# A change to a kernel

A Trainium2 kernel in raw Bass. Each change is traced through the code before it is run; then its result is given, and at the end why.

## The inputs

From the reference program:

~~~python
D_MODEL = 1024
BATCH = 1
SEQ = 128
DEPTH = 2
DEC_BATCH = 1
DEC_SEQ = 512
PAST_LEN = 128
GRID_W = 64
ROPE_BASE = 10000.0
EPS = 1e-6
Q_BLOCK = 128
DA_HEADS = 4
DA_DH = 64
DA_OUT = DA_HEADS * 2 * DA_DH
MLA_HEADS = 8
MLA_Q_RANK = 256
MLA_KV_RANK = 128
MLA_NOPE = 64
MLA_ROPE = 32
MLA_V = 64
MLA_OUT = MLA_HEADS * MLA_V
SWA_HEADS = 8
SWA_KV_HEADS = 2
SWA_DH = 64
WINDOW = 128
W_BLOCK = 128
SWA_OUT = SWA_HEADS * SWA_DH
IN_SIZES = (DA_OUT, DA_OUT, DA_OUT, MLA_Q_RANK, MLA_KV_RANK, MLA_ROPE,
            SWA_HEADS * SWA_DH, SWA_KV_HEADS * SWA_DH, SWA_KV_HEADS * SWA_DH)
IN_COLS = 3 * DA_OUT + MLA_Q_RANK + MLA_KV_RANK + MLA_ROPE + SWA_HEADS * SWA_DH + 2 * SWA_KV_HEADS * SWA_DH
N_EXPERTS = 16
EXPERT_FF = 1024
CAPACITY_FACTOR = 2
kernel_name = 'hybrid_flow_prefix_diffmla_swa_ec'
~~~

The reference program's inputs, by name, type and shape:

~~~text
x_prompt: float32 [1, 128, 1024]
x_sample: float32 [1, 512, 1024]
cache_da_k: float32 [1, 2, 128, 4, 128]
cache_da_v: float32 [1, 2, 128, 4, 128]
cache_mla_ckv: float32 [1, 2, 128, 128]
cache_mla_krope: float32 [1, 2, 128, 32]
cache_swa_k: float32 [1, 2, 128, 2, 64]
cache_swa_v: float32 [1, 2, 128, 2, 64]
c: float32 [1, 1024]
c_ctx: float32 [1024]
w_ada: float32 [2, 1024, 6144]
b_ada: float32 [2, 6144]
norm1: float32 [2, 1024]
norm2: float32 [2, 1024]
w_in: float32 [2, 1024, 2720]
da_lq1: float32 [2, 64]
da_lk1: float32 [2, 64]
da_lq2: float32 [2, 64]
da_lk2: float32 [2, 64]
da_subln: float32 [2, 128]
mla_q_norm: float32 [2, 256]
mla_w_qb: float32 [2, 256, 768]
mla_kv_norm: float32 [2, 128]
mla_w_kvb: float32 [2, 128, 1024]
swa_sink: float32 [2, 8]
w_gate: float32 [2, 1024, 3072]
w_br_da: float32 [2, 512, 1024]
w_br_mla: float32 [2, 512, 1024]
w_br_swa: float32 [2, 512, 1024]
w_o: float32 [2, 1024, 1024]
w_router: float32 [2, 1024, 16]
w_ff1: float32 [2, 16, 1024, 1024]
w_ff3: float32 [2, 16, 1024, 1024]
w_ff2: float32 [2, 16, 1024, 1024]
final_norm: float32 [1024]
~~~

## The kernel

This version passes the check below. Parts that the changes do not touch are left out, as marked.

~~~python
import math
from contextlib import ExitStack
import numpy as np
import concourse.bass as bass
from concourse import mybir
FP32 = mybir.dt.float32
FP32R = mybir.dt.float32r
ALU = mybir.AluOpType
ACT = mybir.ActivationFunctionType
AX = mybir.AxisListType
P = 128
D = 1024
KT = D // P
DEPTH = 2
NLAT, NPR, NCTX = 512, 128, 128
# ... lines 16 to 18 left out
LT = NLAT // P
# ... lines 20 to 34 left out
NE, FF = 16, 1024
CAP_L, CAP_P = 2 * NLAT // NE, 2 * NPR // NE
CAP = CAP_L + CAP_P
PAIRS = NE // 2
SLOTS_P = NE * CAP_P
NEG = -1.0e30
RING = 6
HALF = 4
# ... lines 43 to 117 left out
PAIR_CHUNKS = 2 * 12
# ... lines 119 to 122 left out
def _turns(parts):
    at, out = 0, {}
    for name, n in parts:
        out[name] = at
# ... lines 127 to 133 stand in the diff
    ("mla_heads", MLA_N + 3 * MH), ("mla_out", 16), ("sw_q", 4), ("sw_k", 1), ("sw_rot", 5), ("sw_v", TT),
    ("sw_s", SW_N), ("sw_out", 16), ("o", 8), ("norm2", 1), ("router", 1), ("gather_p", 2),
    ("pairs", 0)])
MM["combine_p"] = _mm_dense + PAIRS * PAIR_MM
# ... lines 138 to 140 left out
TR, _t_dense = _turns([
    ("cols", 1), ("ada", 1), ("da_ctx", 1), ("da_new", 1), ("da", DA_N + TT), ("mla_ctx", 1), ("mla_new", 1),
    ("mla", MLA_N + TT), ("sw_ctx", 1), ("sw_new", 1), ("sw", SW_N + TT), ("h_tok", TT), ("aff", 1),
    ("pos", 1), ("hot_p", 1), ("pairs", 0)])
T_LAYER = _t_dense + PAIRS * PAIR_T
OO, _o_dense = _turns([("da", DA_N), ("mla", MLA_N), ("sw", SW_N), ("pairs", 0)])
# ... lines 147 to 149 left out
AF0, AF1, BF0, BF1, AO, BO = range(6)
UNITS = 2
SPLITS = 4
UK = HALF // UNITS
# ... lines 154 to 160 stand in the diff
    h, t = divmod(i, TT)
    return MM["mla_heads"] + 3 + h * (TT + 3) + t + (3 if t >= 2 and h < MH - 1 else 0)
def mla_prep(h):
# ... lines 164 to 188 left out
def build(nc, a):
    ctx = ExitStack()
    with ctx:
        place = {}
        def sb(name, shape):
            cols_ = int(np.prod(shape[1:]))
            t = nc.alloc_sbuf_tensor_at(name, shape, FP32, offset=arena_at + place["end"])
            place[name] = arena_at + place["end"]
            place["end"] += (cols_ * 4 + 31) // 32 * 32
            assert place["end"] <= ARENA * 4, place["end"]
            return t
        def rounded(name, host, at, shape):
            return nc.alloc_sbuf_tensor_at(name, shape, FP32R, offset=place[host] + 4 * at)
        ARENA = 53184
        arena_at = (nc.sbuf_base + 31) // 32 * 32
        ctx.enter_context(nc.sbuf_tensor("arena", [P, ARENA], FP32))
        place["end"] = 0
        def sem(name):
            return ctx.enter_context(nc.semaphore(name))
        ring = [sb(f"ring{i}", [P, HALF, 512]) for i in range(RING)]
# ... lines 209 to 212 left out
        SCRATCH = 15872
        scratch = sb("scratch", [P, SCRATCH])
        pt = sb("pt", [P, 2, T])
        tmp = [sb(f"tmp{i}", [P, T]) for i in range(3)]
        rstd = tmp_r = sb("rstd", [P, T])
        const = sb("const", [P, CONST_COLS])
        rows = sb("rows", [NROWS, P])
# ... lines 220 to 226 stand in the diff
        ctx_in = sb("ctx_in", [P, 352])
        new_out = sb("new_out", [P, 512])
        stat = sb("stat", [P, 64])
        wr = sb("wr", [P, KT, NE])
        pos_t = sb("pos_t", [P, TT, NE])
        aff = sb("aff", [P, TT, NE])
        def c_(name, rows_=slice(0, P)):
# ... lines 234 to 238 left out
        def view(at, *shape):
            n = int(np.prod(shape))
            assert at + n <= SCRATCH, (at, shape)
            v = scratch[:, at:at + n]
            if len(shape) == 1:
                return v
            if len(shape) == 2:
                return v.rearrange("p (a b) -> p a b", b=shape[1])
            return v.rearrange("p (a b c) -> p a b c", b=shape[1], c=shape[2])
        ident = c_("ident")
        ones = c_("ones")
        da_q, da_k = view(0, 4, T), view(2560, 4, KEYS)
        da_v = view(5632, KEY_TILES, 512)
        da_o = view(8704, 2, 512)
        da_p = [[view(9728 + (2 * i + m) * T, T) for m in range(2)] for i in range(2)]
        da_ctx = view(9728, 512)
        cq, ckv = view(0, 2, T), view(1280, KEYS)
        ml_v = view(2048, KEY_TILES, 512)
        ml_q = [view(5120 + i * T, T) for i in range(2)]
        ml_k = [view(6400 + i * KEYS, KEYS) for i in range(2)]
        ml_otok = view(7936, TT, 512)
        ml_p = [view(10496 + i * T, T) for i in range(2)]
        ml_o = view(2048, 4, T)
        sw_q, sw_kraw = view(0, 4, T), view(2560, KEYS)
        sw_k = view(3328, 2, KEYS)
# ... lines 264 to 270 stand in the diff
        w_hi = [rounded(f"w_hi{i}", "h", i * UK * 512, [P, UK, 512]) for i in range(SPLITS)]
        x_hi = [rounded("xa_hi", "scratch", 6144, [P, KT, CAP]), rounded("xb_hi", "scratch", 7424, [P, KT, P])]
        x_lo = [rounded("xa_lo", "scratch", 6784, [P, KT, CAP]), rounded("xb_lo", "scratch", 8448, [P, KT, P])]
# ... lines 274 to 284 stand in the diff
        ROWS_OF = (CAP, P)
        LAT_OF = (slice(0, CAP_L), slice(P - CAP_L, P))
        PR_OF = (slice(CAP_L, CAP), slice(0, CAP_P))
        aff_e, work_e, mask_e = view(9472, T), view(10112, T), view(10752, T)
        cum_e = view(11392, T)
        ones_e, top8 = view(12032, T), view(12672, 8)
        mm = [ctx.enter_context(nc.psum_tensor(f"mm{i}", [P, 1024], FP32)) for i in range(2)]
        tp = ctx.enter_context(nc.psum_tensor("tp", [P, 1024], FP32))
        oo = [ctx.enter_context(nc.psum_tensor(f"oo{i}", [P, 512], FP32)) for i in range(2)]
        slot_in = [sem(f"slot{i}_in") for i in range(RING)]
        chunks_free = sem("chunks_free")
        mm_full = [sem(f"mm{i}_full") for i in range(2)]
        mm_empty = [sem(f"mm{i}_empty") for i in range(2)]
        t_full, t_empty = sem("t_full"), sem("t_empty")
        o_full = [sem(f"o{i}_full") for i in range(2)]
        o_empty = [sem(f"o{i}_empty") for i in range(2)]
        const_in, x_in = sem("const_in"), sem("x_in")
        small_in, ctx_kin, ctx_vin, sw_vin, wr_in = (sem("small_in"), sem("ctx_kin"), sem("ctx_vin"),
                                                     sem("sw_vin"), sem("wr_in"))
        small_free, layer_free = sem("small_free"), sem("layer_free")
        cols_ready, silu_e, silu_ready, mod_ready = (sem("cols_ready"), sem("silu_e"), sem("silu_ready"),
                                                     sem("mod_ready"))
        lam_e, lam_e_done = sem("lam_e"), sem("lam_e_done")
        sq_ready, sq_used, var_ready, r0_ready = sem("sq_ready"), sem("sq_used"), sem("var_ready"), sem("r0_ready")
        scaled, h_ready = sem("scaled"), sem("h_ready")
        da_roped, da_kctx_sent, nm_ready, p_mixed = (sem("da_roped"), sem("da_ctx_done"), sem("nm_ready"),
                                                     sem("p_mixed"))
        new_ready, new_sent, v_sent = sem("new_ready"), sem("new_sent"), sem("v_sent")
        ss_ready, o_ready = sem("ss_ready"), sem("o_ready")
        rs_ln, rs_done = sem("rs_ln"), sem("rs_done")
        e_ready, merged_ready = sem("e_ready"), sem("merged_ready")
        c_normed, kr_ready, mq_roped = sem("c_normed"), sem("kr_ready"), sem("mq_roped")
        sw_kready, sw_roped = sem("sw_kready"), sem("sw_roped")
        sink_in, sink_e = sem("sink_in"), sem("sink_e")
        x_ready = sem("x_ready")
        lg_ready, lg_e, aff_ready, pos_ready = sem("lg_ready"), sem("lg_e"), sem("aff_ready"), sem("pos_ready")
        hotp_ready, hot_ready, hotw_ready = sem("hotp_ready"), sem("hot_ready"), sem("hotw_ready")
        xhi_ready, xe_ready = sem("xhi_ready"), sem("xe_ready")
# ... lines 323 to 328 stand in the diff
            n = l * MM_USES[j % 2] + j // 2 + 1
            return n if e is None else n + e * (PAIR_MM // 2)
        def t_count(l, j, e):
# ... lines 332 to 336 left out
        def wait_mm_full(eng, l, j, e=None):
            eng.wait_ge(mm_full[j % 2], mm_count(l, j, e))
        def wait_mm_empty(eng, l, j, e=None):
            eng.wait_ge(mm_empty[j % 2], mm_count(l, j, e))
        def wait_mm_read(eng, l, j, e=None):
            eng.wait_ge(mm_empty[j % 2], mm_count(l, j, e) + 1)
        def wait_t_full(eng, l, j, e=None):
            eng.wait_ge(t_full, t_count(l, j, e))
        def wait_t_empty(eng, l, j, e=None):
            eng.wait_ge(t_empty, t_count(l, j, e))
        def wait_t_read(eng, l, j, e=None):
            eng.wait_ge(t_empty, t_count(l, j, e) + 1)
        def wait_o_full(eng, l, j, e=None):
            eng.wait_ge(o_full[j % 2], o_count(l, j, e))
        def wait_o_empty(eng, l, j, e=None):
            eng.wait_ge(o_empty[j % 2], o_count(l, j, e))
        def chunk_use(l, i, e=None):
# ... lines 354 to 359 stand in the diff
            sp.dma_start(const[:, :], a["const"]).then_inc(const_in, 16)
            sp.dma_start(tok[:, 0:LT, :], a["x_sample"][0].rearrange("(t p) c -> p t c", p=P)).then_inc(x_in, 16)
            sp.dma_start(tok[:, PRT, :], a["x_prompt"][0]).then_inc(x_in, 16)
# ... lines 363 to 378 left out
            with sp.Fori(0, DEPTH) as l:
# ... lines 380 to 414 left out
                with sp.Fori(0, PAIRS) as e:
# ... lines 416 to 418 left out
                    for half, blocks in ((0, hidden), (1, hidden), (0, out), (1, out)):
                        for w, c0 in blocks:
                            for k0 in (0, HALF):
                                sp.wait_ge(chunks_free, l * LAYER_CHUNKS + e * PAIR_CHUNKS + (i + 1))
                                sp.dma_start(ring[i % RING][:, :, :],
                                             a[w][l, 2 * e + half, k0 * P:(k0 + HALF) * P, c0:c0 + 512]
                                             .rearrange("(k p) c -> p k c", p=P)).then_inc(slot_in[i % RING], 16)
                                i += 1
            sp.wait_ge(y_ready, 2)
            sp.dma_start(a["y_sample"][0].rearrange("(t p) c -> p t c", p=P), tok[:, 0:LT, :]).then_inc(y_sent, 16)
            sp.dma_start(a["y_prompt"][0], tok[:, PRT, :]).then_inc(y_sent, 16)
            sp.wait_ge(y_sent, 32)
            sp.wait_ge(new_sent, DEPTH * NEW_STORES * 16)
            sp.wait_ge(v_sent, DEPTH * 2 * 16)
        @block.gpsimd
        def _(pool):
            pool.sem_inc(chunks_free, RING)
            pool.sem_inc(small_free, 1)
            for s in (*mm_empty, t_empty, *o_empty, w_used):
                pool.sem_inc(s, 1)
            pool.sem_inc(ye_stored, 32)
            with pool.Fori(0, DEPTH) as l:
# ... lines 441 to 448 stand in the diff
                consumed(MM["da_out"] + 7, 3)
                consumed(MM["da_out"] + 15, 3)
                consumed(MM["mla_in"] + 3, 2)
                consumed(mla_prep(MH - 1) + 2, 2)
# ... lines 453 to 455 left out
                consumed(MM["sw_v"] + TT - 1, 2)
                consumed(MM["sw_out"] + 7, 3)
                consumed(MM["sw_out"] + 15, 3)
                consumed(MM["o"] + 3, 2)
# ... lines 460 to 466 stand in the diff
            pe.wait_ge(const_in, 16)
            pe.wait_ge(x_in, 32)
            for t in range(TT):
                pe.wait_ge(t_empty, t + 1)
                for k in range(KT):
                    last = pe.transpose(tp[:, k * P:(k + 1) * P], tok[:, t, k * P:(k + 1) * P], ident)
                last.then_inc(t_full, 1)
# ... lines 474 to 479 left out
            def norm_sum(l, turn, sq0, used0, tiles):
                wait_mm_empty(pe, l, turn)
# ... lines 482 to 487 left out
            def wait_chunks(l, i, n, e=None):
                for c in range(i, i + n):
                    pe.wait_ge(slot_in[c % RING], 16 * chunk_use(l, c, e))
            def weight(i, k, c0, c1):
                return ring[(i + k // HALF) % RING][:, k % HALF, c0:c1]
            def branch_out(l, chunk, turn, o_t):
                for m in range(KT):
# ... lines 495 to 497 left out
                    m0 = (m % 4) * P
# ... lines 499 to 535 left out
            def turn_outputs(l, j, o_tok, ready, n):
# ... lines 537 to 540 left out
                last.then_inc(t_full, 1)
# ... lines 542 to 551 left out
            with pe.Fori(0, DEPTH) as l:
                pe.wait_ge(small_in, l * SMALL_LOADS * 16 + SMALL_LOADS * 16)
                wait_t_empty(pe, l, TR["cols"])
                pe.transpose(tp[:, 0:NROWS], rows[:, :], ident[0:NROWS, 0:NROWS]).then_inc(t_full, 1)
# ... lines 556 to 567 stand in the diff
                pe.sem_inc(pe_waited, 1)
                for m in range(48):
                    last = pe.transpose(tp[:, 2 * m:2 * m + 2], ada_row[0:2, m * P:(m + 1) * P], ident[0:2, 0:2])
                last.then_inc(t_full, 1)
                norm_sum(l, MM["norm1"], 0, 0, KT)
                pe.wait_ge(ctx_kin, l * 64 + 64)
                wait_t_empty(pe, l, TR["da_ctx"])
                for m in range(4):
                    last = pe.transpose(tp[:, m * P:(m + 1) * P], da_ctx[:, m * P:(m + 1) * P], ident)
                last.then_inc(t_full, 1)
                pe.wait_ge(h_ready, l * 2 + 1)
                c = FIRST["in"]
                for name, cc in (("da_q", c), ("da_k", c + 2)):
                    wait_chunks(l, cc, 2)
                    for m in range(4):
                        j = MM[name] + m
                        wait_mm_empty(pe, l, j)
                        product(mm[j % 2], lambda k: weight(cc, k, m * P, (m + 1) * P), lambda k: h[:, k, :], KT)\
                            .then_inc(mm_full[j % 2], 1)
# ... lines 587 to 808 left out
                for g in range(2):
# ... lines 810 to 815 left out
                    last.then_inc(mm_full[j % 2], 1)
# ... lines 817 to 820 left out
                last.then_inc(t_full, 1)
                def gather(turn, g, e, of):
                    if g == 0:
                        pe.wait_ge(hot_ready, l * PAIRS + of + 1)
                    wait_mm_empty(pe, l, turn, e)
                    for k in range(4):
                        for t in range(LT):
                            last = pe.matmul(mm[turn % 2][:, k * P:(k + 1) * P],
                                             tok[:, t, (4 * g + k) * P:(4 * g + k + 1) * P],
# ... lines 830 to 843 stand in the diff
                    j = job_turn(q, last_pair)
                    out = mm[j % 2]
# ... lines 846 to 852 stand in the diff
                            for i, (a_, b_) in enumerate(((hi, w_lo), (lo, w_hi), (hi, w_hi))):
                                last = pe.matmul(out[0:rows_, bank:bank + 512], a_[:, k, 0:rows_],
# ... lines 855 to 860 stand in the diff
                    pe.wait_ge(hid_ready, (l * PAIRS + e) * 4 + (q + 1))
                    wait_t_empty(pe, l, turn, e)
                    for k in range(4):
# ... lines 864 to 875 stand in the diff
                    job(BF1, e, last_pair)
                    wait_t_read(pe, l, t0 + 1, e)
                    job(AO, e, last_pair)
                    turn_hidden(BF0, t0 + 2, e)
                    if not last_pair:
                        gather(m0 + G0, 0, e, e + 1)
                    turn_hidden(BF1, t0 + 3, e)
                    if not last_pair:
# ... lines 884 to 907 stand in the diff
                for k in range(KT):
                    for g in range(2):
                        last = pe.matmul(mm[j % 2][:, k * P:(k + 1) * P], ye_ptok[:, g, k * P:(k + 1) * P],
                                         hotw_pt[:, g, :], start=(g == 0), stop=(g == 1))
                last.then_inc(mm_full[j % 2], 1)
            norm_sum(DEPTH, 0, 0, 0, KT)
            pe.wait_ge(h_ready, DEPTH * 2 + 1)
            for t in range(TT):
# ... lines 916 to 918 left out
                last.then_inc(t_full, 1)
        @block.scalar
        def _(act):
            def copy(out, in_, scale=1.0):
                return act.activation(out, in_, ACT.Copy, scale=scale)
# ... lines 924 to 939 left out
            def gates(l, turn):
                for m in range(KT):
# ... lines 942 to 945 left out
                    act.activation(tmp[m % 2][:, :], mm[j % 2][:, 0:T], ACT.Exp, scale=-1.0).then_inc(mm_empty[j % 2], 1)
            def exps(l, i0, i, j, out, width, sum_at):
                act.wait_ge(nm_ready, l * NM_LAYER + (i0 + i + 1))
                wait_mm_full(act, l, j)
                act.activation(out, mm[j % 2][:, 0:width], ACT.Exp, bias=stat[:, sum_at:sum_at + 1],
                               accum_out=stat[:, sum_at + 16:sum_at + 17])
            with act.Fori(0, DEPTH) as l:
                act.wait_ge(cols_ready, l + 1)
                lo, hi = ROWS["c"][0], ROWS["c_ctx"][1]
# ... lines 955 to 961 stand in the diff
                act.wait_ge(x_ready, l * 2 + 1)
                squares(l, KT, 0, 0, lambda k: x[:, k, :])
                first_rstd(l, 0)
                shifts(l, 0, 0)
                wait_t_full(act, l, TR["da_ctx"])
                copy(da_k[:, :, NLAT:T], tp[:, 0:512].rearrange("p (m t) -> p m t", m=4)).then_inc(t_empty, 1)
                for m in range(4):
                    j = MM["da_q"] + m
                    wait_mm_full(act, l, j)
                    copy(da_q[:, m, :], mm[j % 2][:, 0:T], DH ** -0.5).then_inc(mm_empty[j % 2], 1)
                for m in range(4):
# ... lines 973 to 975 left out
                    copy(da_k[:, m, T:KEYS], mm[j % 2][:, NLAT:T]).then_inc(mm_empty[j % 2], 1)
                for t in range(TT):
                    j = MM["da_v"] + t
                    wait_mm_full(act, l, j)
                    copy(da_v[:, t if t < LT else PRT + 1, :], mm[j % 2][:, 0:512]).then_inc(mm_empty[j % 2], 1)
# ... lines 981 to 993 left out
                def keep_squares(i):
                    o = OO["da"] + i
                    wait_o_full(act, l, o)
                    act.activation(rstd[:, 0:P], oo[o % 2][:, 0:P], ACT.Square,
                                   accum_out=stat[:, 32 + i % 8:33 + i % 8])
# ... lines 999 to 1136 left out
                for t in range(TT):
                    wait_t_full(act, l, TR["h_tok"] + t)
                    copy(tok[:, t, :], tp[:, :]).then_inc(t_empty, 1)
                for g in range(2):
                    j = MM["gather_p"] + g
                    wait_mm_full(act, l, j)
                    copy(xe_p[:, 4 * g:4 * g + 4, :],
                         mm[j % 2][:, :].rearrange("p (k s) -> p k s", k=4)).then_inc(mm_empty[j % 2], 1)
                wait_t_full(act, l, TR["hot_p"])
                copy(hotw_pt.rearrange("p g s -> p (g s)"), tp[:, 0:2 * P]).then_inc(t_empty, 1)
                def hi_of_chunk(n, e, last_pair=False):
                    i = N_DENSE + n
                    for u in range(UNITS):
                        m = UNITS * n + u
                        p = m - SPLITS
                        if p >= 0:
# ... lines 1153 to 1159 stand in the diff
                            .then_inc(w_hi_ready, 1)
                def hi_of_tokens(turn, g, e):
                    wait_mm_full(act, l, turn, e)
                    v = mm[turn % 2][:, 0:512].rearrange("p (k s) -> p k s", k=4)
                    copy(x_hi[0][:, 4 * g:4 * g + 4, LAT_OF[0]], v[:, :, 0:CAP_L])
                    copy(x_hi[1][:, 4 * g:4 * g + 4, LAT_OF[1]], v[:, :, CAP_L:]).then_inc(xhi_ready, 1)
# ... lines 1166 to 1170 left out
                def silu(q, e, last_pair):
                    j = job_turn(q, last_pair)
                    rows_ = ROWS_OF[q // 2]
# ... lines 1174 to 1176 left out
                def hi_of_hidden(q, turn, e):
                    rows_ = ROWS_OF[q // 2]
                    n = q % 2
                    wait_t_full(act, l, turn, e)
                    copy(hid_hi[:, 4 * n:4 * n + 4, 0:rows_],
                         tp[:, 0:512].rearrange("p (k s) -> p k s", k=4)[:, :, 0:rows_]).then_inc(hid_hi_ready, 1)
                def outputs(q, e, last_pair):
                    half = q - AO
                    j = job_turn(q, last_pair)
                    wait_mm_full(act, l, j, e)
# ... lines 1187 to 1208 stand in the diff
                        if n == 17:
                            silu(BF1, e, last_pair)
                        if n == 21:
                            outputs(AO, e, last_pair)
                            hi_of_hidden(BF0, t0 + 2, e)
                            if not last_pair:
                                hi_of_tokens(m0 + G0, 0, e)
                            hi_of_hidden(BF1, t0 + 3, e)
# ... lines 1217 to 1234 stand in the diff
                act.wait_ge(ye_stored, 32 * PAIRS * l + (32 * PAIRS + 32))
                act.dma_start(ye_ptok, a["ye_pr"].rearrange("e s c -> (e s) c").rearrange("(g p) c -> p g c", p=P))\
                    .then_inc(ye_back, 16)
# ... lines 1238 to 1240 left out
            for t in range(TT):
                wait_t_full(act, DEPTH, t)
                copy(tok[:, t, :], tp[:, :]).then_inc(t_empty, 1)
            act.drain()
            act.sem_inc(y_ready, 2)
        @block.vector
        def _(dve):
            def tt(out, in0, in1, op):
                return dve.tensor_tensor(out, in0, in1, op)
            def ts(out, in0, s1, op0, s2=None, op1=None):
                if op1 is None:
                    return dve.tensor_scalar(out, in0, s1, None, op0)
                return dve.tensor_scalar(out, in0, s1, s2, op0, op1)
            def stt(out, in0, s, in1, op0, op1):
                return dve.scalar_tensor_tensor(out=out, in0=in0, scalar=s, in1=in1, op0=op0, op1=op1)
# ... lines 1256 to 1304 left out
            def turn_probs(l, j, i, n):
                wait_t_full(dve, l, j)
                dve.tensor_copy(pt[:, i % 2, 0:n * P], tp[:, 0:n * P]).then_inc(t_empty, 1)
            for t in range(TT):
                dve.wait_ge(t_full, t + 1)
                dve.tensor_copy(x[:, :, t * P:(t + 1) * P],
                                tp[:, :].rearrange("p (k t) -> p k t", k=KT)).then_inc(t_empty, 1)
            dve.memset(ctx_in[:, :], 0.0)
            dve.drain()
            dve.sem_inc(x_ready, 1)
            dve.sem_inc(layer_free, 1)
            with dve.Fori(0, DEPTH) as l:
                wait_t_full(dve, l, TR["cols"])
                dve.tensor_copy(cols[:, :], tp[:, 0:NROWS])
                dve.drain()
                dve.sem_inc(t_empty, 1)
                dve.sem_inc(cols_ready, 1)
                dve.wait_ge(silu_e, l + 1)
                ts(silu_t[:, :], silu_t[:, :], 1.0, ALU.add)
                dve.drain()
                dve.reciprocal(silu_t[:, :], silu_t[:, :])
# ... lines 1326 to 1333 stand in the diff
                dve.tensor_reduce(lam[:, 0:2], bc[:, 0:4 * DH].rearrange("p (g d) -> p g d", g=2)[:, :, 0:DH],
                                  AX.X, ALU.add).then_inc(lam_e, 1)
                dve.wait_ge(lam_e_done, l + 1)
                tt(lam[:, 4:5], lam[:, 3:4], lam[:, 2:3], ALU.subtract)
# ... lines 1338 to 1343 stand in the diff
                   cols[:, b0:b0 + 48].unsqueeze(2).to_broadcast([P, 48, 2]), ALU.add).then_inc(t_empty, 1)
                dve.drain()
                for n, name in enumerate(("norm1", "norm2")):
# ... lines 1347 to 1554 left out
                def f(v):
                    return v.bitcast(FP32)
                def select(of):
                    for half in range(2):
                        last = tt(hot[:, :, half, :], c_("iota").unsqueeze(1).to_broadcast([P, LT, CAP_L]),
                                  pos_t[:, 0:LT, bass.ds(2 * of + half, 1)].to_broadcast([P, LT, CAP_L]),
                                  ALU.is_equal)
                    last.then_inc(hot_ready, 1)
                def weigh(of):
                    for half in range(2):
# ... lines 1565 to 1577 stand in the diff
                    for half in range(2):
                        cs = LAT_OF[half]
                        last = tt(x_lo[half][:, 4 * g:4 * g + 4, cs], v[:, :, half * CAP_L:(half + 1) * CAP_L],
                                  f(x_hi[half][:, 4 * g:4 * g + 4, cs]), ALU.subtract)
                    last.then_inc(mm_empty[turn % 2], 1)
                def lo_of_prompt(of):
                    dve.wait_ge(xhi_ready, (l * PAIRS + of) * 3 + 3)
# ... lines 1585 to 1589 left out
                    dve.sem_inc(xe_ready, 1)
                def hidden(q, e, last_pair):
                    j = job_turn(q, last_pair)
                    rows_ = ROWS_OF[q // 2]
                    n = q % 2
                    dve.wait_ge(silu_out, (l * PAIRS + e) * 4 + (q + 1))
                    tt(hid[0:rows_, n * 512:(n + 1) * 512], mm[j % 2][0:rows_, 512:1024], tmp[n][0:rows_, 0:512],
                       ALU.mult).then_inc(mm_empty[j % 2], 1)
                    dve.drain()
                    dve.sem_inc(hid_ready, 1)
                def lo_of_hidden(q, e):
                    rows_ = ROWS_OF[q // 2]
                    n = q % 2
                    dve.wait_ge(hid_hi_ready, (l * PAIRS + e) * 4 + (q + 1))
# ... lines 1604 to 1628 stand in the diff
                            lo_of_hidden(BF1, e)
# ... lines 1630 to 1641 stand in the diff
                lo_of_chunk(0, 0)
                lo_of_chunk(1, 0)
# ... lines 1644 to 1652 stand in the diff
                    stt(x[:, k, NLAT:T], mm[j % 2][:, k * P:(k + 1) * P], mod[:, 40 + k, 1:2], x[:, k, NLAT:T],
                        ALU.mult, ALU.add)
                dve.drain()
                for s in (mm_empty[j % 2], x_ready, small_free, layer_free):
                    dve.sem_inc(s, 1)
# ... lines 1658 to 1687 left out
~~~

## The check

Each version is built for the chip and then run in the instruction-level simulator with its race detector on. The run must end, and the outputs must be finite and agree with the reference within bounds. A version can fail by a data race, a semaphore race, a deadlock, NaN or inf, wrong values, a read of memory that it has not written, or a refusal by the build. The simulator fills memory that was never written with NaN and refuses most reads of bytes that still belong to an earlier tile.

## Change 1, to the kernel above

~~~diff
--- before.py
+++ after.py
@@ -127,7 +127,7 @@
         at += n
     return out, at
 DA_N, SW_N, MLA_N = TT * DA_H, TT * SW_H, TT * MH
-PAIR_MM, PAIR_T, PAIR_O = 8, 5, 8
+PAIR_MM, PAIR_T, PAIR_O = 8, 4, 8
 MM, _mm_dense = _turns([
     ("ada", 12), ("norm1", 1), ("da_q", 4), ("da_k", 4), ("da_rot", 8), ("da_v", TT), ("da_s", 2 * DA_N),
     ("da_out", 16), ("mla_in", 4), ("mla_norm", 2), ("kr_rot", 1), ("mla_v", KEY_TILES),
@@ -154,7 +154,12 @@
 PAIR_UNITS = PAIR_CHUNKS * UNITS
 JOB_UNITS = 4 * UNITS
 USED_PAIR = PAIR_UNITS - 6
+ADA_JOB = 2 * UNITS
+ADA_UNITS = 12 * ADA_JOB
+LAYER_UNITS = ADA_UNITS + PAIRS * PAIR_UNITS
+LAYER_USED = ADA_UNITS - 12 + PAIRS * USED_PAIR
 G0, G1 = 5, 6
+COMBINE_AT = JOB_UNITS // 2
 def job_turn(q, last):
     return MM["pairs"] + 2 + (q if q < BO else (5 if last else 7))
 def mla_s(i):
@@ -220,7 +225,9 @@
         cols = sb("cols", [P, NROWS])
         mod = sb("mod", [P, 48, 2])
         gain = sb("gain", [P, 2, KT, 2])
-        silu_c = sb("silu_c", [P, KT, 2])
+        sb("silu_c", [P, 2, KT, 2])
+        c_hi = nc.alloc_sbuf_tensor_at("c_hi", [P, KT, 2], FP32R, offset=place["silu_c"])
+        c_lo = nc.alloc_sbuf_tensor_at("c_lo", [P, KT, 2], FP32R, offset=place["silu_c"] + 8 * KT)
         silu_t = sb("silu_t", [P, 2 * KT])
         bc = sb("bc", [P, 4 * DH + SW_H + 2])
         lam = sb("lam", [P, 8])
@@ -264,7 +271,7 @@
         sw_v = view(4864, KEY_TILES, SW_KV * DH)
         sw_o = view(5632, 2, 512)
         sw_p = [view(6656 + i * 512, 512) for i in range(2)]
-        ada_row = view(0, 6 * D)
+        ada_row = view(9728, 6 * D)
         xe_p = view(0, KT, SLOTS_P)
         ye_ptok = view(0, 2, D)
         w_lo = [rounded(f"w_lo{i}", "scratch", 2048 + i * UK * 512, [P, UK, 512]) for i in range(SPLITS)]
@@ -274,11 +281,13 @@
         hid = view(9472, FF)
         hid_hi = rounded("hid_hi", "h", 2 * CHUNK, [P, KT, P])
         hid_lo = rounded("hid_lo", "scratch", 10496, [P, KT, P])
-        ye = view(11520, D)
+        ye_hi = rounded("ye_hi", "scratch", 11520, [P, D])
+        ye_lo = rounded("ye_lo", "tmp0", 0, [P, D])
         ye_pr = view(12544, D)
         hot = view(13568, LT, 2, CAP_L)
         hotw = view(14080, LT, 2, CAP_L)
-        hotw_t = view(14592, NLAT)
+        hot_t = rounded("hot_t", "scratch", 14592, [P, NLAT])
+        aff_slot = stat[:, 63:64]
         hot_p = view(15104, NE, CAP_P)
         hotw_p = view(15360, NE, CAP_P)
         hotw_pt = view(15616, 2, P)
@@ -323,6 +332,7 @@
         w_hi_ready, w_ready, w_used = sem("w_hi_ready"), sem("w_ready"), sem("w_used")
         silu_out, hid_ready, hid_hi_ready = sem("silu_out"), sem("hid_ready"), sem("hid_hi_ready")
         ye_stored, ye_back, ye_done = sem("ye_stored"), sem("ye_back"), sem("ye_done")
+        ye_hi_ready, aff_slot_ready = sem("ye_hi_ready"), sem("aff_slot_ready")
         y_ready, y_sent = sem("y_ready"), sem("y_sent")
         pe_waited = sem("pe_waited")
         def mm_count(l, j, e):
@@ -354,6 +364,14 @@
             before = LAYER_CHUNKS // RING + (1 if i % RING < LAYER_CHUNKS % RING else 0)
             n = l * before + i // RING + 1
             return n if e is None else n + e * (PAIR_CHUNKS // RING)
+        def pair_part(l, e, m):
+            return l * LAYER_UNITS + e * PAIR_UNITS + (ADA_UNITS + m + 1)
+        def pair_used(l, e, p):
+            return l * LAYER_USED + e * USED_PAIR + (ADA_UNITS - 12 + p - p // JOB_UNITS + 2)
+        def ada_part(l, m):
+            return l * LAYER_UNITS + (m + 1)
+        def ada_used(l, p):
+            return l * LAYER_USED + (p - p // ADA_JOB + 2)
         block = ctx.enter_context(nc.Block())
         @block.sync
         def _(sp):
@@ -441,8 +459,9 @@
                 def consumed(turn, n, e=None):
                     wait_mm_full(pool, l, turn, e)
                     pool.sem_inc(chunks_free, n)
-                for b in range(12):
-                    consumed(MM["ada"] + b, 2)
+                for n in range(24):
+                    pool.wait_ge(w_ready, ada_part(l, n * UNITS + UNITS - 1))
+                    pool.sem_inc(chunks_free, 1)
                 consumed(MM["da_q"] + 3, 2)
                 consumed(MM["da_k"] + 3, 2)
                 consumed(MM["da_v"] + TT - 1, 2)
@@ -460,7 +479,7 @@
                 consumed(MM["o"] + 7, 2)
                 with pool.Fori(0, PAIRS) as e:
                     for n in range(PAIR_CHUNKS):
-                        pool.wait_ge(w_ready, (l * PAIRS + e) * PAIR_UNITS + (n + 1) * UNITS)
+                        pool.wait_ge(w_ready, pair_part(l, e, n * UNITS + UNITS - 1))
                         pool.sem_inc(chunks_free, 1)
         @block.tensor
         def _(pe):
@@ -556,12 +575,16 @@
                 pe.wait_ge(silu_ready, l + 1)
                 for b in range(12):
                     j = MM["ada"] + b
-                    wait_chunks(l, 2 * b, 2)
                     wait_mm_empty(pe, l, j)
-                    for k in range(KT):
-                        last = pe.matmul(mm[j % 2][0:2, 0:512], silu_c[:, k, :], weight(2 * b, k, 0, 512),
-                                         start=(k == 0), stop=(k == KT - 1))
-                    last.then_inc(mm_full[j % 2], 1)
+                    for c in range(ADA_JOB):
+                        m = ADA_JOB * b + c
+                        pe.wait_ge(w_ready, ada_part(l, m))
+                        for kk in range(UK):
+                            k = c * UK + kk
+                            for i, (a_, b_) in enumerate(((c_hi, w_lo), (c_lo, w_hi), (c_hi, w_hi))):
+                                last = pe.matmul(mm[j % 2][0:2, 0:512], a_[:, k, :], b_[m % SPLITS][:, kk, :],
+                                                 start=(k == 0 and i == 0), stop=(k == KT - 1 and i == 2))
+                        last.then_inc(mm_full[j % 2] if c == ADA_JOB - 1 else w_used, 1)
                 wait_mm_read(pe, l, MM["ada"] + 10)
                 wait_mm_read(pe, l, MM["ada"] + 11)
                 wait_t_empty(pe, l, TR["ada"])
@@ -830,14 +853,16 @@
                                              hot[:, t, :, :].rearrange("p a s -> p (a s)"),
                                              start=(t == 0), stop=(t == LT - 1))
                     last.then_inc(mm_full[turn % 2], 1)
-                def turn_hot(turn, e, of):
-                    pe.wait_ge(hotw_ready, l * PAIRS + of + 1)
-                    wait_t_empty(pe, l, turn, e)
-                    for t in range(LT):
-                        last = pe.transpose(tp[:, t * P:(t + 1) * P], hotw[:, t, :, :].rearrange("p a s -> p (a s)"),
-                                            ident)
-                    last.then_inc(t_full, 1)
-                def job(q, e, last_pair):
+                def combine(k, of):
+                    if k == 0:
+                        pe.wait_ge(ye_done, l * PAIRS + of + 1)
+                    j = OO["pairs"] + k
+                    wait_o_empty(pe, l, j, of)
+                    for i, y in enumerate((ye_lo, ye_hi)):
+                        last = pe.matmul(oo[j % 2][:, :], y[:, k * P:(k + 1) * P], hot_t[:, :],
+                                         start=(i == 0), stop=(i == 1))
+                    last.then_inc(o_full[j % 2], 1)
+                def job(q, e, last_pair, before=None):
                     half = q % 2 if q >= AO else q // 2
                     rows_ = ROWS_OF[half]
                     hi, lo = (hid_hi, hid_lo) if q >= AO else (x_hi[half], x_lo[half])
@@ -846,7 +871,7 @@
                     wait_mm_empty(pe, l, j, e)
                     for c in range(JOB_UNITS):
                         n = JOB_UNITS * q + c
-                        pe.wait_ge(w_ready, (l * PAIRS + e) * PAIR_UNITS + (n + 1))
+                        pe.wait_ge(w_ready, pair_part(l, e, n))
                         bank = (c // (2 * UNITS)) * 512
                         for kk in range(UK):
                             k = (c % (2 * UNITS)) * UK + kk
@@ -855,6 +880,8 @@
                                                  b_[n % SPLITS][:, kk, :], start=(k == 0 and i == 0),
                                                  stop=(k == KT - 1 and i == 2))
                         last.then_inc(mm_full[j % 2] if c == JOB_UNITS - 1 else w_used, 1)
+                        if before is not None and COMBINE_AT <= n < COMBINE_AT + KT:
+                            combine(n - COMBINE_AT, before)
                 def turn_hidden(q, turn, e):
                     half, n = q // 2, q % 2
                     rows_ = ROWS_OF[half]
@@ -864,12 +891,17 @@
                         last = pe.transpose(tp[:, k * P:k * P + rows_],
                                             hid[0:rows_, (4 * n + k) * P:(4 * n + k + 1) * P],
                                             ident[0:rows_, 0:rows_])
+                    if q == AF0:
+                        pe.wait_ge(hotw_ready, l * PAIRS + e + 1)
+                        for t in range(LT):
+                            last = pe.transpose(tp[:, (LT + t) * P:(LT + t + 1) * P],
+                                                hotw[:, t, :, :].rearrange("p a s -> p (a s)"), ident)
                     last.then_inc(t_full, 1)
-                def pair(e, last_pair=False):
-                    m0, t0 = MM["pairs"] + 2, TR["pairs"] + 1
+                def pair(e, before=None, last_pair=False):
+                    m0, t0 = MM["pairs"] + 2, TR["pairs"]
                     pe.wait_ge(xe_ready, l * PAIRS + e + 1)
-                    job(AF0, e, last_pair)
-                    job(AF1, e, last_pair)
+                    job(AF0, e, last_pair, before)
+                    job(AF1, e, last_pair, before)
                     turn_hidden(AF0, t0, e)
                     job(BF0, e, last_pair)
                     turn_hidden(AF1, t0 + 1, e)
@@ -884,24 +916,14 @@
                         gather(m0 + G1, 1, e, e + 1)
                     wait_t_read(pe, l, t0 + 3, e)
                     job(BO, e, last_pair)
-                    pe.wait_ge(ye_done, l * PAIRS + e + 1)
-                    if last_pair:
-                        wait_t_read(pe, l, TR["pairs"] + 5, e - 1)
-                    for k in range(KT):
-                        j = OO["pairs"] + k
-                        wait_o_empty(pe, l, j, e)
-                        pe.matmul(oo[j % 2][:, :], ye[:, k * P:(k + 1) * P], hotw_t, start=True, stop=True)\
-                            .then_inc(o_full[j % 2], 1)
-                    if not last_pair:
-                        turn_hot(t0 + 4, e, e + 1)
                 gather(MM["pairs"], 0, None, 0)
                 gather(MM["pairs"] + 1, 1, None, 0)
-                turn_hot(TR["pairs"], None, 0)
-                wait_t_read(pe, l, TR["pairs"])
-                pe.sem_inc(pe_waited, 1)
-                with pe.Fori(0, PAIRS - 1) as e:
-                    pair(e)
-                pair(PAIRS - 1, True)
+                pair(0)
+                with pe.Fori(1, PAIRS - 1) as e:
+                    pair(e, e - 1)
+                pair(PAIRS - 1, PAIRS - 2, True)
+                for k in range(KT):
+                    combine(k, PAIRS - 1)
                 pe.wait_ge(ye_back, l * 16 + 16)
                 j = MM["combine_p"]
                 wait_mm_empty(pe, l, j)
@@ -955,7 +977,23 @@
                 act.activation(silu_t[:, :], cols[:, lo:hi], ACT.Exp, scale=-1.0).then_inc(silu_e, 1)
                 act.wait_ge(lam_e, l + 1)
                 act.activation(lam[:, 2:4], lam[:, 0:2], ACT.Exp).then_inc(lam_e_done, 1)
+                def hi_of_ada(b):
+                    for m in range(ADA_JOB * b, ADA_JOB * (b + 1)):
+                        p = m - SPLITS
+                        if p >= 0:
+                            if p % ADA_JOB == ADA_JOB - 1:
+                                wait_mm_full(act, l, MM["ada"] + p // ADA_JOB)
+                            else:
+                                act.wait_ge(w_used, ada_used(l, p))
+                        i, u = divmod(m, UNITS)
+                        if u == 0:
+                            act.wait_ge(slot_in[i % RING], 16 * chunk_use(l, i))
+                        copy(w_hi[m % SPLITS][:, :, :], ring[i % RING][:, u * UK:(u + 1) * UK, :])\
+                            .then_inc(w_hi_ready, 1)
+                hi_of_ada(0)
                 for b in range(12):
+                    if b < 11:
+                        hi_of_ada(b + 1)
                     j = MM["ada"] + b
                     wait_mm_full(act, l, j)
                     copy(ada_row[0:2, b * 512:(b + 1) * 512], mm[j % 2][0:2, 0:512]).then_inc(mm_empty[j % 2], 1)
@@ -1153,7 +1191,7 @@
                             if p % JOB_UNITS == JOB_UNITS - 1:
                                 wait_mm_full(act, l, job_turn(p // JOB_UNITS, last_pair), e)
                             else:
-                                act.wait_ge(w_used, (l * PAIRS + e) * USED_PAIR + (p - p // JOB_UNITS + 2))
+                                act.wait_ge(w_used, pair_used(l, e, p))
                         if u == 0:
                             act.wait_ge(slot_in[i % RING], 16 * chunk_use(l, i, e))
                         copy(w_hi[m % SPLITS][:, :, :], ring[i % RING][:, u * UK:(u + 1) * UK, :])\
@@ -1187,22 +1225,21 @@
                     if half == 0:
                         act.wait_ge(ye_stored, 32 * (l * PAIRS + e) + 32)
                     copy(ye_pr[PR_OF[half], :], mm[j % 2][PR_OF[half], :])
-                    copy(ye[LAT_OF[half], :], mm[j % 2][LAT_OF[half], :]).then_inc(mm_empty[j % 2], 1)
+                    copy(ye_hi[LAT_OF[half], :], mm[j % 2][LAT_OF[half], :], aff_slot[LAT_OF[half], :])\
+                        .then_inc(ye_hi_ready, 1)
                     act.drain()
-                    if half == 1:
-                        act.sem_inc(ye_done, 1)
                     act.dma_start(a["ye_pr"][2 * e + half], ye_pr[PR_OF[half], :]).then_inc(ye_stored, 16)
                 def pair(e, last_pair=False):
-                    m0, t0 = MM["pairs"] + 2, TR["pairs"] + 1
+                    m0, t0 = MM["pairs"] + 2, TR["pairs"]
                     for n in range(2, PAIR_CHUNKS if last_pair else PAIR_CHUNKS + 2):
-                        if n == PAIR_CHUNKS + 1:
-                            outputs(BO, e, last_pair)
                         hi_of_chunk(n, e, last_pair)
                         if n == 5:
                             silu(AF0, e, last_pair)
                         if n == 9:
                             silu(AF1, e, last_pair)
                             hi_of_hidden(AF0, t0, e)
+                            act.activation(hotw[:, :, :, :].rearrange("p t a s -> p (t a s)"), tp[:, NLAT:2 * NLAT],
+                                           ACT.Copy, accum_out=aff_slot).then_inc(aff_slot_ready, 1)
                         if n == 13:
                             silu(BF0, e, last_pair)
                             hi_of_hidden(AF1, t0 + 1, e)
@@ -1217,18 +1254,12 @@
                             if not last_pair:
                                 hi_of_tokens(m0 + G1, 1, e)
                                 hi_of_prompt(e + 1)
-                    if last_pair:
-                        outputs(BO, e, last_pair)
-                    else:
-                        wait_t_full(act, l, t0 + 4, e)
-                        copy(hotw_t, tp[:, 0:NLAT]).then_inc(t_empty, 1)
+                    outputs(BO, e, last_pair)
                 hi_of_chunk(0, 0)
                 hi_of_chunk(1, 0)
                 hi_of_tokens(MM["pairs"], 0, None)
                 hi_of_tokens(MM["pairs"] + 1, 1, None)
                 hi_of_prompt(0)
-                wait_t_full(act, l, TR["pairs"])
-                copy(hotw_t, tp[:, 0:NLAT]).then_inc(t_empty, 1)
                 with act.Fori(0, PAIRS - 1) as e:
                     pair(e)
                 pair(PAIRS - 1, True)
@@ -1326,8 +1357,12 @@
                 dve.drain()
                 for g, name in enumerate(("c", "c_ctx")):
                     lo, hi = ROWS[name]
-                    last = tt(silu_c[:, :, g], silu_t[:, g * KT:(g + 1) * KT], cols[:, lo:hi], ALU.mult)
-                last.then_inc(silu_ready, 1)
+                    tt(silu_t[:, g * KT:(g + 1) * KT], silu_t[:, g * KT:(g + 1) * KT], cols[:, lo:hi], ALU.mult)
+                dve.drain()
+                silu_v = silu_t[:, :].rearrange("p (g k) -> p k g", g=2)
+                dve.tensor_copy(c_hi[:, :, :], silu_v)
+                dve.drain()
+                tt(c_lo[:, :, :], silu_v, c_hi[:, :, :].bitcast(FP32), ALU.subtract).then_inc(silu_ready, 1)
                 tt(bc[:, 0:DH], bc[:, 0:DH], bc[:, DH:2 * DH], ALU.mult)
                 tt(bc[:, 2 * DH:3 * DH], bc[:, 2 * DH:3 * DH], bc[:, 3 * DH:4 * DH], ALU.mult)
                 dve.drain()
@@ -1338,6 +1373,11 @@
                 dve.drain()
                 tt(lam[:, 5:6], lam[:, 4:5], bc[:, 4 * DH + SW_H:4 * DH + SW_H + 1], ALU.subtract)
                 tt(lam[:, 7:8], col("subln"), bc[:, 4 * DH + SW_H + 1:4 * DH + SW_H + 2], ALU.mult)
+                for m in range(ADA_UNITS):
+                    i, u = divmod(m, UNITS)
+                    dve.wait_ge(w_hi_ready, ada_part(l, m))
+                    tt(w_lo[m % SPLITS][:, :, :], ring[i % RING][:, u * UK:(u + 1) * UK, :],
+                       w_hi[m % SPLITS][:, :, :].bitcast(FP32), ALU.subtract).then_inc(w_ready, 1)
                 b0 = ROWS["b_ada"][0]
                 wait_t_full(dve, l, TR["ada"])
                 tt(mod[:, :, :], tp[:, 0:96].rearrange("p (m g) -> p m g", g=2),
@@ -1565,13 +1605,30 @@
                         last = tt(hotw[:, :, half, :], hot[:, :, half, :],
                                   aff[:, 0:LT, bass.ds(2 * of + half, 1)].to_broadcast([P, LT, CAP_L]), ALU.mult)
                     last.then_inc(hotw_ready, 1)
-                def lo_of_chunk(n, e):
+                def spread(k, of):
+                    j = OO["pairs"] + k
+                    wait_o_full(dve, l, j, of)
+                    stt(x[:, k, 0:NLAT], oo[j % 2][:, :], mod[:, 40 + k, 0:1], x[:, k, 0:NLAT], ALU.mult, ALU.add)\
+                        .then_inc(o_empty[j % 2], 1)
+                def outputs(q, e, last_pair):
+                    half = q - AO
+                    j = job_turn(q, last_pair)
+                    rows_ = LAT_OF[half]
+                    dve.wait_ge(ye_hi_ready, (l * PAIRS + e) * 2 + (half + 1))
+                    stt(ye_lo[rows_, :], mm[j % 2][rows_, :], aff_slot[rows_, :], f(ye_hi[rows_, :]),
+                        ALU.mult, ALU.subtract).then_inc(mm_empty[j % 2], 1)
+                    if half == 1:
+                        dve.drain()
+                        dve.sem_inc(ye_done, 1)
+                def lo_of_chunk(n, e, before=None):
                     i = N_DENSE + n
                     for u in range(UNITS):
                         m = UNITS * n + u
-                        dve.wait_ge(w_hi_ready, (l * PAIRS + e) * PAIR_UNITS + (m + 1))
+                        dve.wait_ge(w_hi_ready, pair_part(l, e, m))
                         tt(w_lo[m % SPLITS][:, :, :], ring[i % RING][:, u * UK:(u + 1) * UK, :],
                            f(w_hi[m % SPLITS][:, :, :]), ALU.subtract).then_inc(w_ready, 1)
+                        if before is not None and 0 <= m - SPLITS - COMBINE_AT < KT:
+                            spread(m - SPLITS - COMBINE_AT, before)
                 def lo_of_tokens(turn, g, e, of):
                     dve.wait_ge(xhi_ready, (l * PAIRS + of) * 3 + (g + 1))
                     v = mm[turn % 2][:, 0:512].rearrange("p (k s) -> p k s", k=4)
@@ -1604,25 +1661,28 @@
                     tt(hid_lo[:, 4 * n:4 * n + 4, 0:rows_],
                        tp[:, 0:512].rearrange("p (k s) -> p k s", k=4)[:, :, 0:rows_],
                        f(hid_hi[:, 4 * n:4 * n + 4, 0:rows_]), ALU.subtract).then_inc(t_empty, 1)
-                def pair(e, last_pair=False):
-                    m0, t0 = MM["pairs"] + 2, TR["pairs"] + 1
+                def pair(e, before=None, last_pair=False):
+                    m0, t0 = MM["pairs"] + 2, TR["pairs"]
                     for n in range(2, PAIR_CHUNKS if last_pair else PAIR_CHUNKS + 2):
-                        lo_of_chunk(n, e)
-                        if n == 3 and not last_pair:
-                            select(e + 1)
-                            dve.drain()
-                            weigh(e + 1)
+                        lo_of_chunk(n, e, before)
                         if n == 5:
                             hidden(AF0, e, last_pair)
                         if n == 9:
                             hidden(AF1, e, last_pair)
+                            dve.wait_ge(aff_slot_ready, l * PAIRS + e + 1)
+                            ts(hot_t[:, :], tp[:, NLAT:2 * NLAT], 0.0, ALU.is_gt)
                             lo_of_hidden(AF0, e)
+                            if not last_pair:
+                                select(e + 1)
+                                dve.drain()
+                                weigh(e + 1)
                         if n == 13:
                             hidden(BF0, e, last_pair)
                             lo_of_hidden(AF1, e)
                         if n == 17:
                             hidden(BF1, e, last_pair)
                         if n == 21:
+                            outputs(AO, e, last_pair)
                             lo_of_hidden(BF0, e)
                             if not last_pair:
                                 lo_of_tokens(m0 + G0, 0, e, e + 1)
@@ -1630,12 +1690,7 @@
                             if not last_pair:
                                 lo_of_tokens(m0 + G1, 1, e, e + 1)
                                 lo_of_prompt(e + 1)
-                    for k in range(KT):
-                        j = OO["pairs"] + k
-                        wait_o_full(dve, l, j, e)
-                        stt(x[:, k, 0:NLAT], oo[j % 2][:, :], mod[:, 40 + k, 0:1], x[:, k, 0:NLAT], ALU.mult, ALU.add)\
-                            .then_inc(o_empty[j % 2], 1)
-                    dve.drain()
+                    outputs(BO, e, last_pair)
                 select(0)
                 dve.drain()
                 weigh(0)
@@ -1644,9 +1699,13 @@
                 lo_of_tokens(MM["pairs"], 0, None, 0)
                 lo_of_tokens(MM["pairs"] + 1, 1, None, 0)
                 lo_of_prompt(0)
-                with dve.Fori(0, PAIRS - 1) as e:
-                    pair(e)
-                pair(PAIRS - 1, True)
+                pair(0)
+                with dve.Fori(1, PAIRS - 1) as e:
+                    pair(e, e - 1)
+                pair(PAIRS - 1, PAIRS - 2, True)
+                for k in range(KT):
+                    spread(k, PAIRS - 1)
+                dve.drain()
                 j = MM["combine_p"]
                 wait_mm_full(dve, l, j)
                 for k in range(KT):
~~~

### Trace

1. Hunks, in order.
 - PAIR_T goes from 5 to 4. New constants are ADA_JOB 4, ADA_UNITS 48, LAYER_UNITS, LAYER_USED and COMBINE_AT 4.
 - `silu_c` becomes the host of `c_hi`/`c_lo` in FP32R.
 - `ada_row` moves from scratch 0 to scratch 9728.
 - `ye` becomes `ye_hi` (scratch 11520) and `ye_lo` (hosted at `tmp0`). `hotw_t` becomes `hot_t`, and `aff_slot` is stat column 63.
 - Semaphores `ye_hi_ready` and `aff_slot_ready` are new, with count helpers for `w_ready`, `w_hi_ready` and `w_used`.
 - Pool frees ada chunks on `w_ready`.
 - PE splits ada into three products per k, replaces `turn_hot` by four transposes in `turn_hidden(AF0)`, and delays `combine` into the next pair's AF0/AF1 jobs. One `pe_waited` increment goes.
 - ACT gains `hi_of_ada`, the `aff_slot` activation and a scaled `ye_hi` copy.
 - DVE gains the c split, the ada low parts, `hot_t`, `outputs` and `spread`.

2. Do the unit counts agree? A layer has 12 ada jobs of 4 units (48) and 8 pairs of 48 units. Each ada job gives 3 `w_used` and one `mm_full`, so 36 per layer. Each pair has 6 jobs of 8 units and gives 42, which is USED_PAIR. Pool's initial increment is the extra 1: `ada_used(l, 0)` is 2, the initial 1 plus unit 0. `pair_used(0, 0, 0)` is 36 + 2 = 38, after 1 + 36 + 1. `pair_part(0, 0, 0)` is 49, the 49th unit. These agree.

3. Can the ada pipeline lock? ACT runs `hi_of_ada(0)`, then `hi_of_ada(1)`: m=4 waits for unit 0, and m=7 waits for `mm_full` of job 0. Only then does it copy job 0 out. PE's job 1 uses the other mm tile, so it does not need that copy. Job 2 needs job 0's `mm_empty`, which ACT gives before `hi_of_ada(2)`. DVE reaches its 48-unit loop after `lam_e_done`, which ACT gives before any `hi_of_ada`. The last trip, b=11, skips the look-ahead. No cycle shows.

4. Does moving `ada_row` collide with anything? It spans 9728 to 15871 on partitions 0 and 1; 9728 + 6144 = 15872, exactly SCRATCH. Its old place overlapped `w_lo` at 2048 to 6143, so the move is needed. But `da_ctx = view(9728, 512)` begins at the same bytes. ACT's `copy(ada_row[0:2, b * 512:(b + 1) * 512], ...)` with b=0 writes all 512 columns of `da_ctx` on partitions 0 and 1. PE later runs `pe.wait_ge(ctx_kin, l * 64 + 64)` and transposes `da_ctx`. The load and its own waits are in the left-out sync lines, which the diff does not alter. Nothing printed holds that load back until the `ada_row` transposes are done. This is a serious suspicion, but its deciding line is not shown.

5. The t turns: `turn_hidden(AF0)` fills tp 0:512 with hidden and 512:1024 with `hotw`, under one `t_full`. ACT reads the first half, then sums the second into `aff_slot` with its main output dumped into `hotw`. PE has finished reading `hotw` by then. DVE waits for `aff_slot_ready`, makes `hot_t`, then `lo_of_hidden` gives `t_empty`. The two engines read the second bank one after the other. `weigh(e + 1)` rewrites `hotw` after the same wait. Each row of the transposed `hotw` should hold one nonzero affinity, so the sum is that slot's weight. Ordered.

6. `aff_slot` reuse: DVE's `outputs(BO, e)` reads it at the end of pair e. ACT rewrites it at n=9 of e+1 after a `t_full` that depends on `hid_ready` from DVE's later `hidden(AF0, e + 1)`. DVE issues that after `outputs(BO, e)`, with a drain before its increment. Closed.

7. `hot_t` reuse: combines for pair e run at units 4 to 11 of e+1. `spread(k)` falls at m = 8 + k, so k=7 is at m=15 (chunk 7), and it waits for `o_full`. DVE rewrites `hot_t` at chunk 9. Closed. `ye_hi` is rewritten at chunk 21, behind `w_used` increments that follow unit 11. Also closed.

8. Who else uses the bytes of `ye_lo`? It takes 1024 floats from the start of `tmp0`. T is 640, so `tmp[0]` is floats 0 to 639 and `tmp[1]` is 640 to 1279. `hidden` reads `tmp[n][0:rows_, 0:512]` after `silu_out`, so ACT's `silu(AF0)` fills floats 0 to 511 on partitions 0 to 79. `combine(k)` reads `y[:, k * P:(k + 1) * P]`, so k = 0 to 3 covers exactly those floats.

9. Are those combines finished before `silu(AF0, e + 1)`? PE at AF0: unit 4 then combine 0, unit 5 then 1, unit 6 then 2, unit 7 then 3. At unit 7 the code is `last.then_inc(mm_full[j % 2] if c == JOB_UNITS - 1 else w_used, 1)`, and only afterwards `combine(n - COMBINE_AT, before)`. So `mm_full` for AF0 fires before combine 3 is issued.

10. What has ACT waited for at `silu(AF0)`? It comes after chunk 5, units 10 and 11. Unit 10 waits for p=6 (`w_used`), and unit 11 for p=7, which is `wait_mm_full` of AF0. Unit 12, whose wait for p=8 would cover combine 3, comes after silu. The body's three left-out lines are unchanged, and `silu` receives no semaphore of the new combine. Combine 3 further waits on `wait_o_empty`, given by DVE's `spread(1)` at m=9, and ACT awaits no DVE increment for that. Thus ACT's write of floats 384 to 511 and PE's read of `ye_lo` there have no ordering edge. The Trainium skill's overview page says engines run in parallel and synchronize only through semaphores. This occurs in every pair from 1 to 7.

11. Does the same strike `tmp[1]`? Combines 5 to 7 read floats 640 to 1023 at units 9 to 11, and `silu(AF1)` waits for the `mm_full` of unit 15. That one is ordered. DVE's writes of `ye_lo` at n=21 follow its own reads in `hidden(BF1)` at n=17.

12. Remaining places: the delayed `spread` accumulates into x for the same tokens, and the tail `spread` plus `dve.drain()` precedes the norm. The scaled `copy` with a `[P, 1]` scale and `stt` with one PSUM tensor input are legal. The FP32R operands are written by rounding engines. The dropped `pe_waited` increment has no printed waiter.

13. Weighing: step 10's missing edge is independent of timing and lies in printed code, since `mm_full` is signalled before the combine that still reads `tmp0`. The `ada_row`/`da_ctx` overlap would, if unguarded, also be a race and would come earlier. Both point to the race detector. Forecast: a data race, on `ye_lo` against `tmp[0]` or on `da_ctx`.

Verdict before the run: it fails with a data race (chance of passing: 5 in 100).

### Result

The version failed with a semaphore race.

~~~text
SemaphoreRace: Activation (I-7789) waits for semaphore $170 w_used >= 2, which can be met by Pool (I-812) (incremented it to 1), PE (I-1175) (incremented it to 2) and also by PE (I-1175) (incremented it to 2), PE (I-1184) (incremented it to 3), PE (I-1193) (incremented it to 4): on hardware the wait may pass after either.
~~~

## Trying a fix

The message says that `w_used` >= 2, meant as Pool's initial increment plus PE's unit 0 (I-1175), can also be met by PE alone: I-1175, then I-1184 and I-1193, units 1 and 2 of ada job 0. `ada_used(l, 0)` is 2. Pool raises `w_used` last in `for s in (*mm_empty, t_empty, *o_empty, w_used)`, after `chunks_free` and `mm_empty` have released the loads and PE. I-1184 follows I-1175 but neither Pool's increment nor the wait. The new ada units set this off, since they raise `w_used` at the kernel's start. The repair must put Pool's increment before every release; its first line does that without changing a count. The same slip, work placed behind its release, stands in `job`: steps 9 and 10 show combine 3 behind AF0's `mm_full`. Starting combines one unit earlier puts it in front.

~~~diff
--- before.py
+++ after.py
@@ -160,5 +160,5 @@
 LAYER_USED = ADA_UNITS - 12 + PAIRS * USED_PAIR
 G0, G1 = 5, 6
-COMBINE_AT = JOB_UNITS // 2
+COMBINE_AT = JOB_UNITS // 2 - 1
 def job_turn(q, last):
     return MM["pairs"] + 2 + (q if q < BO else (5 if last else 7))
@@ -451,7 +451,8 @@
         @block.gpsimd
         def _(pool):
+            pool.sem_inc(w_used, 1)
             pool.sem_inc(chunks_free, RING)
             pool.sem_inc(small_free, 1)
-            for s in (*mm_empty, t_empty, *o_empty, w_used):
+            for s in (*mm_empty, t_empty, *o_empty):
                 pool.sem_inc(s, 1)
             pool.sem_inc(ye_stored, 32)
~~~

PE's first unit needs a load that waits for `chunks_free`, so every PE increment now follows Pool's. All totals stay. Combines run at units 3 to 10 and spreads at 7 to 14; combine 4, behind AF0's `mm_full`, reads floats 512 to 639, which `hidden` never uses. `spread(7)` still precedes the rewrite of `hot_t`. The main remaining risk is the load of `da_ctx` over `ada_row`: its guard is not printed and a race there is likely. Chance of passing: 37 in 100.

The patched version failed with a data race.

~~~text
RaceCondition: Single-core race (core 0)
READ(scratch_58) without proper synchronization with prior op WRITE(scratch_58) that updates ctx_kin to 16, but this READ only waited on ctx_kin >= 0. The prior op is SDMA packets on HWDGE queue of SP (qSPDynamicHW) engines 0,1,2,3,4,5,6,7,8,9,10,11,12,13,14,15 (#42 on engine 0).
Prior Instruction I-354 :  SP DMACopy out=[dt.float32@scratch_58_set+9728:[[15872, 128], [1, 512]], R64[SP_bcreg0_lo:SP_bcreg0_hi]] in=[dt.float32@in_cache_da_k_set:R[SP_tmp_352][[512, 128], [1, 512]], R64[SP_bcreg0_lo:SP_bcreg0_hi]] queue=qSPDynamicHW mode=Copy oob_is_err=True cce_op=AluOpType.bypass single_packet=False ant_dge_precooked=True  update:S[ctx_kin]+=16
[cut]
~~~

### A second try, on top of the first

The `w_used` race is gone; the new one, which it hid, is step 4's suspicion. The prior op, I-354, is SP's load of `in_cache_da_k` into scratch columns 9728 to 10239 on 128 partitions, raising `ctx_kin` to 16: it fills `da_ctx`. A read of scratch waited only for `ctx_kin` >= 0. The message is cut before it names the reader; likely it is PE's transposes of `ada_row[0:2, ...]`, before `pe.wait_ge(ctx_kin, l * 64 + 64)`. The change put `ada_row` at 9728 to 15871, so its first 512 columns are `da_ctx`'s. An earlier wait would order the read but leave the load overwriting ACT's first copy. The repair must separate the bytes: from 10240 on, scratch has 5632 of 6144 columns, and the last 512 can use `pt`, which follows it.

~~~diff
--- before.py
+++ after.py
@@ -272,5 +272,5 @@
         sw_o = view(5632, 2, 512)
         sw_p = [view(6656 + i * 512, 512) for i in range(2)]
-        ada_row = view(9728, 6 * D)
+        ada_row = nc.alloc_sbuf_tensor_at("ada_row", [P, 6 * D], FP32, offset=place["scratch"] + 4 * 10240)
         xe_p = view(0, KT, SLOTS_P)
         ye_ptok = view(0, 2, D)
~~~

`ada_row` now starts where `da_ctx` ends, clear of `w_lo` at 2048 to 6143. It covers floats 0 to 511 of `pt`; scratch's 63488 bytes are a multiple of 32, so no gap lies between. The printed writer of `pt`, `turn_probs`, runs after `TR["ada"]` has been read. Remaining risks are an unprinted early use of `pt`, another load over these bytes, or a third hidden fault; none shows in printed lines. Chance of passing: 70 in 100.

The patched version passed the check.

The pass confirms that the patched version has neither reported race; it was not run on a chip. Separate bytes cure the `da_ctx` fault at the cost of 512 columns of `pt`. The word "must" was too strong in both tries: ordering the load after the `ada_row` transposes would also serve, as would dropping Pool's `w_used` increment and lowering both counts. No run tested `COMBINE_AT` alone, and its safety rests partly on a guess at `silu`'s left-out lines.

## Why change 1 failed

Where every increment is 1, as here, a wait for at least a count that the waiting engine does not already know to be reached tolerates an increment that it did not count only if that increment is ordered after the wait, or after the increments that it did count. PE's units 1 and 2 of ada job 0 were ordered after neither, because one counted increment was Pool's. In the original kernel the first `w_used` came in the pairs. By then later `chunks_free` increments from Pool, passed on through the loads to PE, stood between.

The second fault has its own rule: two views of the same bytes need an order between every access to one and every write to the other. At scratch 0, `ada_row` lay clear of `da_ctx`, so before the change the load needed no such order.

A chip would not be harmed by the `w_used` wait: Pool adds only 1, so a value of 2 always includes unit 0, and the Trainium skill's TensorE page has matmuls finish in program order. Moving Pool's increment therefore only satisfies the check. The `da_ctx` overlap is different: there a DMA could overwrite ACT's data.

The trace in hindsight. Step 2 went wrong: "`ada_used(l, 0)` is 2, the initial 1 plus unit 0". The total was right, but it assumed that Pool's increment precedes PE's. The check would have been to ask what PE awaits before its first `w_used`, and where the printed Pool loop puts that semaphore. Step 3 looked only for a cycle.

Step 4's suspicion was right: once the semaphore race was gone, the load of `da_ctx` raced. Its forecast of a data race named a real fault, but not the one that stopped the first run.

The order in steps 9 and 10 is printed: `mm_full` of AF0 precedes combine 3. That `silu` writes those floats of `tmp[0]` is inferred from what `hidden` reads. No run reported that race: the first run stopped before the pairs, and the first try then moved the combines one unit earlier. Step 13 ranked these two first, though ACT's wait at unit 4 precedes both its first `ada_row` copy and the pairs.

To carry over. When a change moves the first use of a semaphore earlier, check that any initial increment by another engine that a wait counts is still ordered before each increment that the wait does not count, unless that one is ordered after the wait; a correct total does not show it. When it moves a buffer, check every other view of the new bytes, loads included.
